# A change to a kernel

A Trainium2 kernel in raw Bass. Each change is traced through the code before it is run; then its result is given, and at the end why.

## The inputs

From the reference program:

~~~python
D_MODEL = 1024
BATCH = 1
SEQ = 256
DEPTH = 2
MEM_LEN = 256
EPS = 1e-6
Q_BLOCK = 128
A_HEADS = 8
A_QK_DIM = 64
A_V_DIM = 2 * A_QK_DIM
A_WIDTH = A_HEADS * A_V_DIM
B_WIDTH = D_MODEL // 2
CONV_W = 3
C_HEADS = 12
C_DIM = 128
C_WIDTH = C_HEADS * C_DIM
X_HEADS = 4
X_DIM = 128
X_WIDTH = X_HEADS * X_DIM
EVEN_MIX = A_WIDTH + B_WIDTH + X_WIDTH
ODD_MIX = C_WIDTH + X_WIDTH
EVEN_IN = 4 * A_WIDTH + 4 * B_WIDTH + 2 * X_WIDTH
ODD_IN = 4 * C_WIDTH + C_HEADS + 2 * X_WIDTH
N_EVEN = (DEPTH + 1) // 2
N_ODD = DEPTH // 2
HG_HEADS = 4
HG_DK = 128
HG_DV = 128
HG_WIDTH = HG_HEADS * HG_DK
HG_CHUNK = 32
CV_CH = D_MODEL - HG_HEADS * HG_DV
CV_K = 31
IN_COLS = 4 * HG_WIDTH + 2 * CV_CH
POOL_WINDOWS = (2, 4, 8, 16)
POOL_GROUPS = len(POOL_WINDOWS)
POOL_CH = D_MODEL // POOL_GROUPS
XA_HEADS = 4
XA_DH = D_MODEL // XA_HEADS
D_FF = -(-(8 * D_MODEL) // (3 * 256)) * 256
ALPHA = (2 * DEPTH) ** 0.25
BETA = (8 * DEPTH) ** -0.25
LN_EPS = 1e-5
RMS_EPS = 1e-6
def setup_inputs(seed=0):
    out = dict(first_inputs(seed))
    for name, value in second_inputs(seed + 1).items():
        if name != "x":
            out[name + "_2"] = value
    return out
def setup_inputs(seed=0):
    import zlib
    import numpy as np
    out = dict(_drawn_inputs(seed))
    spreads = {}
    factors = {'e_norm_g': 3.073,
     'e_a_q_norm_g': 8.0,
     'e_a_k_norm_g': 8.0,
     'e_a_out_norm_g': 7.713,
     'e_b_conv_b': 8.0,
     'e_x_q_norm_g': 8.0,
     'e_x_k_norm_g': 8.0,
     'e_mem_norm_g': 8.0,
     'o_norm_g': 8.0,
     'o_c_q_norm_g': 8.0,
     'o_c_k_norm_g': 8.0,
     'o_x_q_norm_g': 8.0,
     'o_x_k_norm_g': 8.0,
     'o_mem_norm_g': 8.0,
     'lb_param_2': 6.399,
     'mem_ln_g_2': 8.0,
     'mem_ln_b_2': 5.507,
     'hg_norm_g_2': 8.0,
     'cv_b_2': 64.0,
     'cv_ln_g_2': 200.0,
     'cv_ln_b_2': 200.0,
     'pool_scale_2': 8.0}
    for name, (base, spread) in spreads.items():
        noise = np.random.default_rng([zlib.crc32(name.encode()), seed]).standard_normal(out[name].shape)
        drawn = base * np.exp(spread * noise) if base else spread * noise
        out[name] = __import__('jax').numpy.asarray(drawn.astype(out[name].dtype))
    for name, factor in factors.items():
        out[name] = (out[name] * factor).astype(out[name].dtype)
    return out
~~~

## The kernel

This version passes the check below. Parts that the changes do not touch are left out, as marked.

~~~python
from contextlib import ExitStack
import numpy as np
import concourse.bass as bass
from concourse import mybir
F32 = mybir.dt.float32
F32R = mybir.dt.float32r
ALU = mybir.AluOpType
ACT = mybir.ActivationFunctionType
AX = mybir.AxisListType
P = 128
SEQ = 256
D = 1024
# ... lines 13 to 34 left out
UNIT0, BANK0 = {}, {}
_u = _k = 0
for _name, _kind, _n in PHASES:
    UNIT0[_name], BANK0[_name] = _u, _k
# ... lines 39 to 56 left out
HEADS = ([("A", h) for h in range(A_HEADS)] + [("X", h) for h in range(X_HEADS)]
# ... lines 58 to 69 left out
    phase, before, count, out_name = BESIDE[name]
# ... lines 71 to 81 left out
        return BANK0["e_beside"] + 2 * (hd // 4) + 2
    name, before, _, _ = BESIDE["o"]
    return BANK0[name] + before + 4 * (hd // 4) + 2
def z_unit(kind, hd):
    if kind in "AX":
        return BANK0["e_nat"] + 16
    name, before, _, _ = BESIDE["o"]
    z = hd // 2
    return BANK0[name] + before + (4 * (z // 2) + 2 + z % 2 if kind == "C" else C_HEADS + z) + 1
# ... lines 91 to 97 stand in the diff
    GCOL[_n] = _c
    _c += _r
for _n, _r in G2_ROWS:
    GCOL[_n] = _c
    _c += _r
G2_N = _c - 16
GCOL["cv_w"] = _c
G3_N = CV_K * 4
G_N = _c + G3_N
POWS = [("mem", 2), ("x", 2), ("mk_e", 8), ("aq", 32), ("ak", 32), ("xq_e", 8), ("h1", 2), ("mk_o", 8),
        ("cq", 24), ("ck_0", 16), ("ck_1", 8), ("xq_o", 8), ("mem2_0", 1), ("mem2_1", 1), ("hg", 8)]
# ... lines 109 to 111 left out
POW_AT, POW_N = {}, {}
_c = 0
for _i, (_n, _w) in enumerate(POWS):
    POW_AT[_n] = (_c, _w)
    POW_N[_n] = _i + 1
    _c += _w
POW_W = _c
TURNS = [("mem", 4), ("x", 4), ("h1", 4), ("h2", 4), ("mem2", 4), ("mix0", 4), ("xa0", 4), ("mix1", 4), ("xa1", 4)]
# ... lines 120 to 124 left out
def turned(name, groups=None):
    return TURN_AT[name] + (dict(TURNS)[name] if groups is None else groups)
# ... lines 127 to 145 left out
def build_program(nc, t, out):
    with ExitStack() as ctx:
        def sb(name, words, dt=F32):
            return ctx.enter_context(nc.sbuf_tensor(name, [P, words], dt))
        def sem(name):
            return ctx.enter_context(nc.semaphore(name))
# ... lines 152 to 158 left out
        nat = sb("nat", 14 * D)
        mkv = sb("mkv", 4 * D)
        att = sb("att", 4992)
        cst = sb("cst", C_N)
        gT = sb("gT", G_N)
        bc = sb("bc", 12)
        qs = sb("qs", 5)
        pow_in, pow_out = sb("pow_in", POW_W), sb("pow_out", POW_W)
# ... lines 167 to 171 left out
        bank = [ctx.enter_context(nc.psum_tensor(f"bank{i}", [P, 512], F32)) for i in range(8)]
# ... lines 173 to 187 left out
        def tv(ap):
            return ap.rearrange("p (k n) -> p k n", n=SEQ)
        hv = two(h[:, :], D)
        uh, ul, yh_, yl_ = tv(u_hi), tv(u_lo), tv(y_hi[:, :]), tv(y_lo[:, :])
        nrm = two(att[:, 0:2 * D], D)
        memA = tv(mkv[:, 2 * D:4 * D])
        MKT = tv(mkv[:, 0:D])
        MV = two(mkv[:, D:2 * D], 512)
        KT2 = tv(mkv[:, 0:2 * D])
        V2 = two(mkv[:, 2 * D:4 * D], D)
        def region(at, w):
            return two(nat[:, at:at + 2 * w], w)
        eQ, eK, eV, eZ = (region(2048 * i, D) for i in range(4))
        eXQ, eXZ = region(8192, 512), tv(nat[:, 9216:10240])
        eBH, eBC, eBB, eBZ = (tv(nat[:, 10240 + 1024 * i:11264 + 1024 * i]) for i in range(4))
        MKN = region(6144, 512)
        oQ, oK, oV = (region(3072 * i, 1536) for i in range(3))
        oZ = tv(nat[:, 9216:12288])
        oXQ, oXZ = region(12288, 512), tv(nat[:, 13312:14336])
        HA, HG, HQ, SF, SN = (tv(nat[:, 1024 * i:1024 * i + 1024]) for i in range(5))
        HV, GG = region(5120, 512), region(6144, 512)
        LF, HB, KT = (tv(nat[:, 7168 + 1024 * i:8192 + 1024 * i]) for i in range(3))
        KN, STM = region(0, 512), region(1024, 512)
        ON, SQ = region(3072, 512), region(4096, 512)
        STATE = nat[:, 10240:14336].rearrange("p (n w) -> p n w", w=512)
# ... lines 213 to 219 stand in the diff
        PSC = nat[:, 4096:5120]
        SG, HF = nat[:, 6144:7168], nat[:, 7168:8192]
        PM = nat[:, 8192:9728].rearrange("p (g n) -> p g n", n=384)
        PW = tv(nat[:, 9728:11776])
        PT_ = tv(att[:, 2 * D:4 * D])
        KT1 = tv(nat[:, 11776:13824])
        MLG, MLB = nat[:, 10240:11264], nat[:, 11264:12288]
        qk = [att[:, 512 * i:512 * i + 512] for i in range(2)]
        Sb = [att[:, 1024 + 768 * i:1792 + 768 * i] for i in range(2)]
        pT = [att[:, 2560 + 512 * i:3072 + 512 * i] for i in range(2)]
        ys = [att[:, 3584 + 512 * i:4096 + 512 * i] for i in range(2)]
        tp = att[:, 4608:4992]
        rows = nat[:, 13312:13696]
        msq = nat[:, 7168:8192]
# ... lines 234 to 250 left out
        lbs = small[:, 144:148]
        decay = small[:, 148:180]
        epsc = small[:, 180:181]
        w_landed = [sem("w_landed0"), sem("w_landed1")]
        hi_done, lo_done = sem("hi_done"), sem("lo_done")
        half_done, row0_done = sem("half_done"), sem("row0_done")
        bank_out = sem("bank_out")
        evacuated = sem("evacuated")
        x_in, cst_in, mem2_in = [sem("x_in0"), sem("x_in1")], sem("cst_in"), sem("mem2_in")
# ... lines 260 to 266 stand in the diff
        dve_step, act_step, pool_step = sem("dve_step"), sem("act_step"), sem("pool_step")
        gains_t, gains_ready = sem("gains_t"), sem("gains_ready")
        lam_sum, lam_exp = sem("lam_sum"), sem("lam_exp")
        nrm_ready = sem("nrm_ready")
        tT, tV, tL = sem("tT"), sem("tV"), sem("tL")
        memG_v, memG_ready = sem("memG_v"), sem("memG_ready")
        memA_in, ln_done, mem_ln_in = sem("memA_in"), sem("ln_done"), sem("mem_ln_in")
        mkn_ready, mk_t, mk_ready = sem("mkn_ready"), sem("mk_t"), sem("mk_ready")
        conv_ready, conv_hi, conv_lo = sem("conv_ready"), sem("conv_hi"), sem("conv_lo")
        qk_ready = sem("qk_ready")
        gate_ready = sem("gate_ready")
        h_ready = sem("h_ready")
        cf_split, cf_mm, cf_act, cf_dve, cum_mm, cum_ready = (
            sem(n) for n in ("cf_split", "cf_mm", "cf_act", "cf_dve", "cum_mm", "cum_ready"))
# ... lines 281 to 289 stand in the diff
        lb_exp, lb_sub = sem("lb_exp"), sem("lb_sub")
        h_split = sem("h_split")
        gate_part, gate_on, up_part, up_sum = (sem(n) for n in ("gate_part", "gate_on", "up_part", "up_sum"))
        pm_mm, pm_ev, pm_out, pw_scaled = sem("pm_mm"), sem("pm_ev"), sem("pm_out"), sem("pw_scaled")
        stored = sem("stored")
        block = ctx.enter_context(nc.Block())
        @block.sync
        def _(sp):
# ... lines 298 to 368 left out
            def row(r0, c, src, width=P):
                sp.dma_start(rows[r0:r0 + src.shape[0], c:c + width], src).then_inc(rows2_in, 16)
            row(0, P, t["e_b_conv_w"][0].rearrange("w (k p) -> (w k) p", p=P))
            row(12, P, t["e_b_conv_b"][0].rearrange("(k p) -> k p", p=P))
            for i, name in enumerate(("cv_b_2", "cv_ln_g_2", "cv_ln_b_2")):
                row(16 + 4 * i, P, t[name][0].rearrange("(k p) -> k p", p=P))
            row(28, P, t["lb_param_2"].rearrange("w (k p) -> (w k) p", p=P))
            for i, name in enumerate(("e_a_q_norm_g", "e_a_k_norm_g")):
                row(40 + i, P, t[name], 64)
                row(40 + i, P + 64, t[name], 64)
            for i, name in enumerate(("e_x_q_norm_g", "e_x_k_norm_g", "o_c_q_norm_g", "o_c_k_norm_g",
                                      "o_x_q_norm_g", "o_x_k_norm_g")):
                row(42 + i, P, t[name])
# ... lines 382 to 387 stand in the diff
            load(1, False, 4, t["e_w_mem_kv"][0][512:1024, 512:1024].rearrange("(k p) n -> p k n", p=P))
            w = t["e_w_in"][0]
            u = pairs(4, w, 0, 8)
            u = pairs(u, w, 6144, 2)
            u = pairs(u, w, 3072, 4)
            u = k8(u, w, 6656, 2)
            u = pairs(u, w, 2048, 4)
            u = k8(u, w, 4096, 8)
# ... lines 396 to 406 left out
            u = UNIT0["ab_t"]
# ... lines 408 to 432 left out
        def _(pe):
# ... lines 434 to 438 left out
            def k8_unit(slot, bk, xh, xl, wait_lo, wait_bank, fresh=None, between=None):
                for half in range(2):
                    if fresh is not None:
                        pe.wait_ge(tL, fresh[half])
# ... lines 443 to 445 left out
                    if half == 0 and wait_bank is not None:
                        pe.wait_ge(evacuated, wait_bank)
# ... lines 448 to 454 left out
            def row_unit(slot, part, banks, xh, xl, wait_lo, wait_bank, fresh=None, between=None):
                for half in range(2):
                    if fresh is not None:
                        pe.wait_ge(tL, fresh[half])
# ... lines 459 to 461 left out
                    for m in range(2):
                        if part == 0 and half == 0 and wait_bank is not None:
                            pe.wait_ge(evacuated, wait_bank + m)
# ... lines 465 to 500 left out
            def down_unit(slot, kt, wait_lo, first, last, banks=DOWN, wait_bank=None, between=None):
# ... lines 502 to 515 left out
                for half in range(2):
# ... lines 517 to 519 left out
                    for m in range(2):
                        xs = slice(P * m, P * m + P)
                        for n in range(2):
                            at = 2048 * slot + 1024 * half + 512 * n
                            if wait_bank is not None and half == 0 and m == 1 and n == 1:
                                pe.wait_ge(evacuated, wait_bank)
# ... lines 526 to 535 left out
            def turn_pairs(src, count, banks=(6, 7)):
                for _ in range(count):
                    n = turn_n[0]
                    turn_n[0] += 1
                    if n >= 4:
                        pe.wait_ge(tL, n - 1)
# ... lines 542 to 547 left out
            def turn_tile(src, m):
                for kh in range(2):
                    n = turn_n[0]
                    turn_n[0] += 1
                    pe.wait_ge(tL, n - 3)
# ... lines 553 to 572 left out
            def turn_mk(n):
                pe.wait_ge(mkn_ready, n)
                pe.wait_ge(tL, turn_n[0])
# ... lines 576 to 580 left out
            def st_turn_qk(g):
# ... lines 582 to 584 left out
                if hd == 0:
                    pe.wait_ge(qk_ready, {"A": 1, "X": 2, "C": 3, "Y": 5}[kind])
# ... lines 587 to 600 left out
            def st_scores(g):
# ... lines 602 to 605 left out
                if kind == "G":
                    pe.wait_ge(evacuated, BANK0["xq0" if g < 32 else "xq1"] + hd + 1)
                if kind in "XY" and hd == 0:
                    pe.wait_ge(mk_ready, 1 if kind == "X" else 2)
# ... lines 610 to 623 left out
                elif kind == "C":
                    b = bank[SC[pr]]
                    row = pick[0:12, hd:hd + 1].to_broadcast([12, P])
# ... lines 627 to 656 left out
            def st_values(g):
# ... lines 658 to 674 left out
                if kind in "AC" and hd % 2 == 0:
                    pe.wait_ge(evacuated, v_unit(kind, hd))
# ... lines 677 to 696 left out
            def attention(name):
                lo, hi = PASS[name]
                for s in range(lo, hi + LAG):
# ... lines 700 to 711 left out
                    elif kind == "DN":
                        if j == 0:
                            pe.wait_ge(evacuated, BANK0[phase] + before + count)
# ... lines 715 to 743 left out
            def ffn(name, layer):
# ... lines 745 to 754 left out
                def gate_up(off, lo_w, ev_w, up_w, fresh=None):
                    for half in range(2):
                        if fresh is not None:
                            pe.wait_ge(tL, fresh[half])
                        pe.wait_ge(lo_done, lo_w + half)
                        if half == 0:
                            pe.wait_ge(evacuated, ev_w)
# ... lines 762 to 779 left out
                def gate_up_tiles(lo_w, ev_w, up_w, fresh, between):
                    slots = (base % 2, (base + 1) % 2)
                    banks = ((0, 1), (6, 7))
                    pe.wait_ge(tL, fresh[0])
                    pe.wait_ge(evacuated, ev_w)
# ... lines 785 to 791 left out
                    pe.wait_ge(tL, fresh[1])
# ... lines 793 to 851 left out
                down_unit(u % 2, 2 * ((FFN_STEPS - 1) % 2), 2 * u + 1, False, True)
            pe.wait_ge(id_in, 16)
            pe.wait_ge(mrow_in, 16)
            pe.transpose(bank[5][:, 0:8], rows[0:8, 0:P], ident[0:8, 0:8]).then_inc(gains_t, 1)
            for m in range(2):
                pe.wait_ge(mem_in[m], 16)
            turn_pairs(nrm, 4, (6, 7, 2, 3))
            pe.wait_ge(rows_in, 16)
# ... lines 860 to 866 stand in the diff
            row_of("e_kv", 2, yh_, yl_)
            pe.wait_ge(nrm_ready, 2)
            pe.wait_ge(memA_in, 4)
            turn_pairs(nrm, 2)
            row_of("e_kv", 3, yh_, yl_, between=lambda: turn_pairs(nrm, 2))
            row_phase("e_nat", uh, ul, 4, fresh=tuple(turned("x", n + 1) for n in range(4)))
            turn_mk(1)
            row_phase("e_nat", uh, ul, 10, 4)
# ... lines 875 to 883 left out
            row_phase("o_kv", yh_, yl_, 2, 2)
            row_phase("o_nat", uh, ul, 6, fresh=tuple(turned("h1", n + 1) for n in range(4)))
# ... lines 886 to 889 left out
            for m in range(2):
                for k in range(8):
                    xs = slice(P * m, P * m + P)
# ... lines 893 to 926 left out
            def key_turn():
                pe.wait_ge(hg_k, 1)
# ... lines 929 to 931 left out
                mm.then_inc(hg_tr, 1)
            def chunk_scores():
# ... lines 934 to 937 left out
                mm.then_inc(hg_st, 1)
            def state_part(n):
                if n == 0:
                    pe.wait_ge(hg_kn, 1)
                    pe.wait_ge(evacuated, BANK0["ab_nat"] + 2)
                if n >= 2:
                    pe.wait_ge(hg_s, n - 1)
# ... lines 945 to 948 left out
                mm.then_inc(hg_ds, 1)
            def chunk_out(m):
                pe.wait_ge(hg_sm, 2)
# ... lines 952 to 954 left out
                for j in range(4):
# ... lines 956 to 958 left out
                    pe.wait_ge(hg_s, n)
# ... lines 960 to 963 left out
                mm.then_inc(hg_o, 1)
            def out_turn():
                pe.wait_ge(hg_y, 1)
# ... lines 967 to 970 left out
                mm.then_inc(hg_yt, 1)
# ... lines 972 to 991 left out
            pe.wait_ge(tL, turned("mem2"))
# ... lines 993 to 1000 left out
            pe.wait_ge(hg_sm, 2)
# ... lines 1002 to 1052 left out
        def _(act):
            steps = [0]
            def mark(ins):
                ins.then_inc(act_step, 1)
                steps[0] += 1
            def hi(slot, half, landed, free):
# ... lines 1059 to 1063 left out
                act.activation(w_hi[:, at:at + 1024], w_raw[:, at:at + 1024], ACT.Copy).then_inc(hi_done, 1)
            def step(u, evac, kappa, i=None, between=None, after=None, b=None):
                v = u + 2
                i_land, i_half = (16 * i, 4 * i) if i is not None else (0, 0)
                live = i is not None or v < UNITS
                if live:
                    hi(v % 2, 0, i_land + 16 * (v // 2 + 1), i_half + (2 * u + 1))
                if between is not None:
                    between()
                act.wait_ge(half_done, i_half + (2 * u + 2))
                if evac is not None:
                    evac(kappa % 2 if b is None else b)
                if after is not None:
                    after()
                if live:
                    hi(v % 2, 1, i_land + 16 * (v // 2 + 1), i_half + (2 * u + 2))
# ... lines 1080 to 1086 left out
            def copy_out(dst, col, func=ACT.Copy):
                def go(b):
                    act.activation(dst(col), two(bank[b][:, :], SEQ), func).then_inc(evacuated, 1)
                return go
# ... lines 1091 to 1105 left out
            def row_out(dst, col, func=ACT.Copy):
                def go(m, b):
                    to = dst[:, m, 512 * col:512 * col + 512] if isinstance(col, int) else dst[:, m, bass.ds(512 * col, 512)]
                    act.activation(to, bank[b][:, :], func).then_inc(evacuated, 1)
                return go
            def scaled_out(dst):
                at = POW_AT["mem"][0]
                def go(m, b):
                    act.activation(dst[:, m, :], bank[b][:, :], ACT.Copy, scale=pow_out[:, at + m:at + m + 1])\
                        .then_inc(evacuated, 1)
# ... lines 1116 to 1150 left out
            def t_dst(r):
                return lambda c: r[:, bass.ds(2 * c, 2), :] if not isinstance(c, int) else r[:, 2 * c:2 * c + 2, :]
            hi_n = [0]
            def turned_hi(dh, g, count, banks=(6, 7)):
                for _ in range(count):
# ... lines 1156 to 1158 left out
                    for j in range(2):
                        k = 2 * (n % 4) + j
                        ins = act.activation(dh[:, k, :], bank[banks[n % len(banks)]][:, SEQ * j:SEQ * j + SEQ], ACT.Copy,
                                             scale=gT[:, g + k:g + k + 1])
                    ins.then_inc(tV, 1)
            def tile_hi(dh, m, k0=0):
                for kh in range(2):
# ... lines 1166 to 1168 left out
                    act.activation(dh[:, k0 + 4 * kh:k0 + 4 * kh + 4, P * m:P * m + P], two(bank[TURN_BANKS[n % 4]][:, :], P),
                                   ACT.Copy).then_inc(tV, 1)
# ... lines 1171 to 1180 left out
            def mem_gain(k, col):
                act.activation(yh_[:, k, :], memA[:, k, :], ACT.Copy, scale=gT[:, col + k:col + k + 1]).then_inc(memG_v, 1)
            def mk_gain(n, col):
                act.wait_ge(mk_t, n)
                for j in range(2):
                    ins = act.activation(MKT[:, 2 * j:2 * j + 2, :], tv(bank[6 + j][:, :]), ACT.Copy,
                                         scale=gT[:, col:col + 1])
# ... lines 1188 to 1190 left out
            def st_qk(g):
# ... lines 1192 to 1199 left out
                if kind in "AC":
                    kg = GCOL["ak" if kind == "A" else "ck"]
                    ins = act.activation(qk[g % 2][:, SEQ:512], bank[TRB][:, SEQ:512], ACT.Copy,
                                         scale=gT[:, kg:kg + 1])
                ins.then_inc(a_qk, 1)
            def st_exp(g):
# ... lines 1206 to 1222 left out
                else:
                    for m in range(2):
                        cs = slice(SEQ * m, SEQ * m + SEQ)
                        ins = act.activation(Sb[p][:, cs], bank[SC[p]][:, cs], ACT.Exp, bias=nmax[p][:, m:m + 1],
                                             accum_out=rsum[p][:, m:m + 1])
                ins.then_inc(a_ex, 1)
            def st_copy_p(g):
# ... lines 1230 to 1233 left out
                act.activation(pT[g % 2][:, 0:n], bank[PTB][:, 0:n], ACT.Copy).then_inc(a_pe, 1)
            def st_square(g):
# ... lines 1236 to 1240 left out
                for m in range(2):
                    if m == 1 or g > 0:
                        act.wait_ge(act_step, steps[0])
                    ins = act.activation(tp[:, 256:384], bank[OB][:, P * m:P * m + P], ACT.Square,
                                         accum_out=ssq[g % 2][:, m:m + 1])
# ... lines 1246 to 1248 left out
            def st_y_hi(g):
# ... lines 1250 to 1260 left out
                act.activation(y_hi[:, SEQ * k0:SEQ * (k0 + n)], src[:, 0:SEQ * n], ACT.Copy,
                               scale=qs[:, 4:5] if kind == "A" else 1.0).then_inc(a_yh, 1)
# ... lines 1263 to 1290 left out
            def cross(layer):
                q, o, g = f"xq{layer}", f"xo{layer}", PASS[f"x{layer}"][0]
                def query(j, between=None, after=None):
                    def scaled(b):
                        act.activation(XQT[:, 2 * j:2 * j + 2, :], tv(bank[b][:, :]), ACT.Copy,
                                       scale=float(SEQ) ** -0.5).then_inc(evacuated, 1)
# ... lines 1297 to 1314 left out
            def ffn(name, layer):
# ... lines 1316 to 1322 left out
                def gate(par, count):
                    act.wait_ge(evacuated, kb - hs + count)
# ... lines 1325 to 1360 left out
            act.dma_start(rows[32:40, 0:P], t["e_norm_g"][0].rearrange("(k p) -> k p", p=P)).then_inc(rows_in, 16)
            act.wait_ge(gains_t, 1)
            act.activation(gT[:, 0:8], bank[5][:, 0:8], ACT.Copy).then_inc(gains_ready, 1)
# ... lines 1364 to 1371 left out
            for n, b in enumerate((6, 7, 2, 3)):
                act.wait_ge(tL, n + 1)
                act.activation(memA[:, 2 * n:2 * n + 2, :], tv(bank[b][:, :]), ACT.Copy).then_inc(memA_in, 1)
            act.wait_ge(gains_t, 2)
            act.activation(gT[:, 8:16], bank[4][:, 0:8], ACT.Copy).then_inc(gains_ready, 1)
# ... lines 1377 to 1381 left out
            act.activation(gT[:, 16:G_N], bank[5][:, 0:G_N - 16], ACT.Copy).then_inc(gains_ready, 1)
# ... lines 1383 to 1403 left out
            act.activation(yh_[:, 8:12, :], eBC, ACT.Copy).then_inc(conv_hi, 1)
# ... lines 1405 to 1411 left out
            kv_beside_turn("o_kv", "o_norm_g")
            kv_rest("o_kv")
            row_stream("o_nat", 0, 6, oQ)
            mk_gain(2, GCOL["oxk"])
# ... lines 1416 to 1423 left out
            for j in range(OUT_TAIL, 7):
                step(UNIT0["o_out"] + j, None, None)
            for m in range(2):
                tile_hi(uh, m)
            step(UNIT0["o_out"] + 7, None, None)
            step(UNIT0["ab_t"], copy_out(t_dst(HA), 0), BANK0["ab_t"])
            def gate_out():
                act.wait_ge(half_done, 2 * UNIT0["ab_t"] + 4)
                copy_out(t_dst(HG), 0, ACT.Sigmoid)((BANK0["ab_t"] + 1) % 2)
            turn_step(UNIT0["ab_t"] + 1, lambda: tile_hi(yh_, 0, 8), gate_out, lambda: tile_hi(yh_, 1, 8))
            step(UNIT0["ab_t"] + 2, copy_out(t_dst(HA), 1), BANK0["ab_t"] + 2)
            step(UNIT0["ab_t"] + 3, copy_out(t_dst(HG), 1, ACT.Sigmoid), BANK0["ab_t"] + 3)
            for j in range(2):
                def forget(b, j=j):
                    act.activation(SF[:, 2 * j:2 * j + 2, :], tv(bank[b][:, :]), ACT.Sigmoid)
                    act.activation(SN[:, 2 * j:2 * j + 2, :], tv(bank[b][:, :]), ACT.Sigmoid,
                                   scale=-1.0).then_inc(evacuated, 1)
                step(UNIT0["ab_t"] + 4 + j, forget, BANK0["ab_t"] + 4 + j)
            act.wait_ge(hg_f, 1)
            act.wait_ge(evacuated, BANK0["ab_t"] + 6)
            for f in range(4):
                ins = act.activation(LF[:, f, :], SF[:, f, :], ACT.Ln, scale=oml[:, f:f + 1], bias=lb[:, f:f + 1])
            ins.then_inc(hg_ln, 1)
            step(UNIT0["ab_t"] + 6, copy_out(t_dst(HQ), 0), BANK0["ab_t"] + 6)
            act.wait_ge(hg_b, 1)
            act.activation(SF, HB, ACT.Exp)
# ... lines 1450 to 1460 stand in the diff
                    ins = act.activation(DIAG[i % 2][:, P * f:P * f + P], ident, ACT.Copy, scale=gT[:, w:w + 1])
                ins.then_inc(diag_ready, 1)
            def keys_out():
                act.wait_ge(hg_tr, 1)
                for m in range(2):
                    ins = act.activation(KN[:, m, :], bank[2 + m][:, :], ACT.Copy)
                ins.then_inc(hg_kn, 1)
# ... lines 1468 to 1477 stand in the diff
            row_of("ab_nat", 1, row_out(HV, 0), keys_out)
            for i in range(CV_PE):
                diagonals(i)
            row_of("ab_nat", 2, None)
            row_of("ab_nat", 3, row_out(GG, 0, ACT.Silu))
            among("xk0", 0, copy_out(t_dst(KT2), 0))
            among("xk0", 1, copy_out(t_dst(KT2), 1), lambda: chunk_out(0))
            among("xk0", 2, copy_out(t_dst(KT2), 2), lambda: chunk_out(1))
            among("xk0", 3, copy_out(t_dst(KT2), 3))
# ... lines 1487 to 1489 left out
            def deviation():
                act.wait_ge(cv_var, 1)
                act.activation(CR, bank[7][:, 0:SEQ], ACT.Sqrt, bias=epsc, scale=1.0 / B_W).then_inc(cv_sd, 1)
            row_of("xv0", 3, row_out(V2, 1), deviation)
            for f in range(4):
                act.wait_ge(cv_x, f + 1)
                g, b = GCOL["cv_ln_g_2"] + f, GCOL["cv_ln_b_2"] + f
                act.activation(CA[:, f, :], CA[:, f, :], ACT.Silu, scale=gT[:, g:g + 1], bias=gT[:, b:b + 1])\
                    .then_inc(cv_v, 1)
            for j in range(4):
                step(UNIT0["ab_out"] + j, None, None)
            for layer in range(2):
                if layer == 1:
                    row_stream("xv1", 0, 2, V2)
                    for c in range(4):
                        act.wait_ge(pm_mm, c + 1)
                        act.activation(PT_[:, 2 * c:2 * c + 2, :], tv(bank[2 + c][:, :]), ACT.Copy).then_inc(pm_ev, 1)
                    row_of("xv1", 2, None)
                    row_turn("xv1", 3, row_out(V2, 1), lambda: tile_hi(uh, 0), lambda: tile_hi(uh, 1))
                else:
                    beside_norm("xk1a", t_dst(KT1))
                cross(layer)
                if layer == 0:
                    beside_norm("xk1b", t_dst(KT1[:, 4:8, :]))
# ... lines 1514 to 1518 left out
        def _(pool):
# ... lines 1520 to 1523 left out
            def power(name):
                at, w = POW_AT[name]
                pool.wait_ge(pow_asked, POW_N[name])
                pool.tensor_tensor(pow_out[:, at:at + w], pow_in[:, at:at + w], mhalf[:, 0:w], ALU.pow)\
                    .then_inc(pow_done, 1)
            power("mem")
            pool.dma_start(bc[:, :], t["o_c_forget_b"].to_broadcast([P, 12])).then_inc(bc_in, 16)
            pool.dma_start(tp[:, 0:256], t["e_a_lambda"].rearrange("l a b -> l (a b)").to_broadcast([P, 256]))\
                .then_inc(lam_in, 16)
            for name in ("x", "mk_e", "aq", "ak", "xq_e"):
                power(name)
            for g in range(A_HEADS):
                pool.wait_ge(a_sq, g + 1)
                pool.tensor_scalar(ssq[g % 2], ssq[g % 2], 1.0 / P, EPS, ALU.mult, ALU.add).then_inc(pool_step, 1)
# ... lines 1538 to 1540 left out
            pool.dma_start(cf_raw.rearrange("p (k n) -> p k n", n=12),
                           t["o_w_in"][0][:, 6144:6156].rearrange("(k p) n -> p k n", p=P)).then_inc(cf_in, 16)
            for name in ("h1", "mk_o", "cq", "ck_0", "ck_1", "xq_o"):
                power(name)
            for n, (ap, name) in enumerate(((MLG, "mem_ln_g_2"), (MLB, "mem_ln_b_2"))):
                pool.wait_ge(a_yl, 24 + n)
                pool.dma_start(ap, t[name].rearrange("(a d) -> a d", a=1).to_broadcast([P, D])).then_inc(mem_ln_in, 16)
            pool.wait_ge(a_yl, 28)
            pool.dma_start(two(att[:, 0:2 * D], D), t["mem_2"][0].rearrange("(m p) n -> p m n", p=P))\
# ... lines 1550 to 1557 stand in the diff
            behind = {"xa0": ("xq0", 2), "ffn0": ("ffn0", 4), "xa1": ("xq1", 2), "ffn1": ("ffn1", 4)}
            def ln_rows(i, g, b):
                if i:
                    pool.wait_ge(ln_done, 2 * i)
                if LNS[i] in behind:
                    after_unit(*behind[LNS[i]])
                pool.dma_start(LNG, g.to_broadcast([P, D])).then_inc(ln_in, 16)
                pool.dma_start(LNB, b.to_broadcast([P, D])).then_inc(ln_in, 16)
            def row_of(name, layer):
                return t[name][layer:layer + 1, :]
            pool.wait_ge(hg_yl, 1)
            for i, name in enumerate(LNS):
                what = {"mix": "mix", "xa0": "xa", "xa1": "xa", "ffn": "ffn"}[name[:3]]
                ln_rows(i, row_of(f"ln_{what}_g_2", int(name[-1])), row_of(f"ln_{what}_b_2", int(name[-1])))
                if name == "ffn0":
# ... lines 1573 to 1577 left out
                    pool.dma_start(PSC, t["pool_scale_2"].to_broadcast([P, D])).then_inc(pool_in, 16)
# ... lines 1579 to 1581 left out
        def _(v):
            steps = [0]
            def mark(ins):
                ins.then_inc(dve_step, 1)
                steps[0] += 1
            def wait_own():
                v.wait_ge(dve_step, steps[0])
# ... lines 1589 to 1591 left out
            def lo(slot, half, ready):
                v.wait_ge(hi_done, ready)
                at = 2048 * slot + 1024 * half
                v.tensor_tensor(w_lo[:, at:at + 1024], w_raw[:, at:at + 1024],
                                w_hi[:, at:at + 1024].bitcast(F32), ALU.subtract).then_inc(lo_done, 1)
# ... lines 1597 to 1686 left out
            def turned_lo(dh, dl, g, count, banks=(6, 7)):
                for _ in range(count):
# ... lines 1689 to 1696 left out
                    ins.then_inc(tL, 1)
            def tile_lo(dh, dl, m, k0=0):
                for kh in range(2):
# ... lines 1700 to 1703 left out
                    v.tensor_tensor(dl[:, ks, ts], two(bank[TURN_BANKS[n % 4]][:, :], P), dh[:, ks, ts].bitcast(F32),
                                    ALU.subtract).then_inc(tL, 1)
            def mem_lo(k, n):
                g = GCOL["o_mem_norm_g"] + k
                v.wait_ge(memG_v, n + 1)
                v.scalar_tensor_tensor(yl_[:, k, :], memA[:, k, :], gT[:, g:g + 1], yh_[:, k, :].bitcast(F32),
                                       ALU.mult, ALU.subtract).then_inc(memG_ready, 1)
# ... lines 1711 to 1726 left out
            def lo_of(u, half):
                lo(u % 2, half, 2 * u + 1 + half)
# ... lines 1729 to 1802 left out
            def st_y(g):
# ... lines 1804 to 1806 left out
                v.wait_ge(evacuated, z_unit(kind, hd))
# ... lines 1808 to 1824 left out
            def st_y_lo(g):
# ... lines 1826 to 1829 left out
                if kind == "A":
                    v.scalar_tensor_tensor(y_lo[:, s], bank[YTB][:, 0:SEQ], qs[:, 4:5], y_hi[:, s].bitcast(F32),
                                           ALU.mult, ALU.subtract).then_inc(a_yl, 1)
                    return
                src = bank[OB] if kind == "G" else ys[g % 2]
                v.tensor_tensor(y_lo[:, s], src[:, 0:SEQ * n], y_hi[:, s].bitcast(F32), ALU.subtract).then_inc(a_yl, 1)
            def gated_conv(part):
                cw, cb = GCOL["e_b_conv_w"], GCOL["e_b_conv_b"]
                if part == 0:
                    v.wait_ge(evacuated, BANK0["e_beside"] + 10)
# ... lines 1840 to 1852 left out
                else:
                    v.wait_ge(evacuated, BANK0["e_beside"] + 12)
# ... lines 1855 to 1858 left out
            def attention(name):
                lo_, hi_ = PASS[name]
                for s in range(lo_, hi_ + LAG):
# ... lines 1862 to 1872 left out
                    if name == "o" and s == lo_:
                        v.wait_ge(evacuated, BANK0[phase] + before)
# ... lines 1875 to 1882 left out
            def cross(layer):
                q, o, g = UNIT0[f"xq{layer}"], UNIT0[f"xo{layer}"], PASS[f"x{layer}"][0]
                def two_ahead(u, h=None):
                    lo_of(u + 2, 0)
                    if h is not None and h < 4:
                        st_combine(g + h)
                    if h is not None and h >= 2:
                        st_y_lo(g + h - 2)
                    lo_of(u + 2, 1)
# ... lines 1892 to 1902 left out
            def ffn(name, layer):
# ... lines 1904 to 1910 left out
                def gate_in(par, count):
                    v.wait_ge(gate_part, count)
                    both(SG, par, (0, 1)).then_inc(evacuated, 1)
# ... lines 1914 to 1957 left out
            def finish_hidden(par, count, to=None):
# ... lines 1959 to 1964 left out
                v.tensor_tensor(y_lo[:, s], f, y_hi[:, s].bitcast(F32), ALU.subtract).then_inc(h_split, 1)
# ... lines 1966 to 1978 left out
            v.wait_ge(lam_in, 16)
# ... lines 1980 to 2021 left out
            v.wait_ge(evacuated, 2)
# ... lines 2023 to 2028 left out
            v.wait_ge(evacuated, kb + 4)
# ... lines 2030 to 2033 left out
            v.wait_ge(evacuated, kb + 8)
# ... lines 2035 to 2039 left out
            v.wait_ge(evacuated, kb + 10)
# ... lines 2041 to 2046 left out
            v.tensor_tensor(yl_[:, 8:12, :], eBC, yh_[:, 8:12, :].bitcast(F32), ALU.subtract).then_inc(conv_lo, 1)
# ... lines 2048 to 2066 left out
            v.wait_ge(evacuated, BANK0["o_kv"] + 2)
# ... lines 2068 to 2073 left out
            v.tensor_tensor(cf_lo[:, :], cf_raw, cf_hi[:, :].bitcast(F32), ALU.subtract).then_inc(cf_split, 1)
            stream("o_nat", 0, 6)
            kb = BANK0["o_nat"]
            v.wait_ge(evacuated, kb + 6)
# ... lines 2078 to 2081 left out
            v.wait_ge(evacuated, kb + 10)
            head_norm(oK[:, :, 0:1024], att[:, 0:2048], 8, P, "ck_0")
            v.wait_ge(cf_mm, 1)
            v.wait_ge(bc_in, 16)
# ... lines 2086 to 2097 left out
            v.tensor_tensor(cfl, cft, cfl, ALU.subtract).then_inc(cf_dve, 1)
# ... lines 2099 to 2101 left out
            v.wait_ge(evacuated, kb + 12)
# ... lines 2103 to 2116 left out
                tile_ask(nrm, "mem2", m)
# ... lines 2118 to 2126 left out
            for m in range(2):
                norm_tile(nrm, "mem2", m, MLG, MLB).then_inc(nrm_ready, 1)
            stream("ab_t", 0, 1)
            lo_of(UNIT0["ab_t"] + 3, 0)
            for m in range(2):
                tile_lo(yh_, yl_, m, 8)
            lo_of(UNIT0["ab_t"] + 3, 1)
            def up(g):
                v.wait_ge(evacuated, BANK0["ab_t"] + 2 * g + 2)
                wait_own()
                fs = slice(2 * g, 2 * g + 2)
                mark(v.tensor_tensor(UP[:, fs, 30:], HA[:, fs, :], HG[:, fs, :], ALU.mult))
                done(up_ready)
            tap, tap_step = [0, 0], [0, 0, 0, 0]
            def taps(g, n):
                for _ in range(n):
                    k = tap[g]
                    if k >= CV_K - CV_PE:
                        return
                    tap[g] += 1
                    for f in (2 * g, 2 * g + 1):
                        wcol = GCOL["cv_w"] + 4 * k + f
                        ws = gT[:, wcol:wcol + 1]
                        if k == 0:
                            b = GCOL["cv_b_2"] + f
                            mark(v.tensor_scalar(CA[:, f, :], UP[:, f, 0:SEQ], ws, gT[:, b:b + 1], ALU.mult, ALU.add))
                        else:
                            v.wait_ge(dve_step, tap_step[f])
                            mark(v.scalar_tensor_tensor(CA[:, f, :], UP[:, f, k:k + SEQ], ws, CA[:, f, :],
                                                        ALU.mult, ALU.add))
                        tap_step[f] = steps[0]
            def two_ahead(u, first=None, second=None):
                lo_of(u + 2, 0)
                if first is not None:
                    first()
                lo_of(u + 2, 1)
                if second is not None:
                    second()
            def scans():
                v.wait_ge(hg_ln, 1)
# ... lines 2167 to 2183 stand in the diff
                hm = cst[:, C_HG:C_HG + P].rearrange("p (a b) -> p a b", a=1).to_broadcast([P, 4, P])
                for m in range(2):
                    v.tensor_tensor(STM[:, m, :].rearrange("p (a b) -> p a b", b=P),
                                    bank[4 + m][:, :].rearrange("p (a b) -> p a b", b=P), hm, ALU.mult).then_inc(hg_sm, 1)
            def state(n):
                v.wait_ge(hg_ds, n + 1)
                b = bank[6 + n % 2]
                if n == 0:
                    v.tensor_copy(STATE[:, 1, :], b[:, :]).then_inc(hg_s, 1)
                    return
                v.wait_ge(hg_s, n)
                for f in range(4):
                    s = slice(P * f, P * f + P)
# ... lines 2197 to 2218 stand in the diff
                wait_own()
# ... lines 2220 to 2229 stand in the diff
                wait_own()
                for j in range(2):
                    mark(v.tensor_tensor(CA[:, 2 * j:2 * j + 2, :], CA[:, 2 * j:2 * j + 2, :], tv(bank[4 + j][:, :]), ALU.add))
                done(conv_ready)
            tu, nu, ku, vu = (UNIT0[n] for n in ("ab_t", "ab_nat", "xk0", "xv0"))
            mark(v.memset(UP, 0.0))
            up(0)
            taps(0, 2)
            two_ahead(tu + 2, lambda: taps(0, 2))
            taps(0, 1)
            two_ahead(tu + 3, lambda: taps(0, 2))
            up(1)
# ... lines 2242 to 2253 stand in the diff
            two_ahead(nu + 1, lambda: taps(0, 1))
            masked_scores()
            state(0)
            lo_of(nu + 4, 0)
            taps(0, 2)
            state(1)
            lo_of(nu + 4, 1)
            taps(1, 2)
            state(2)
            lo_of(nu + 5, 0)
            taps(0, 2)
            state(3)
            lo_of(nu + 5, 1)
            taps(1, 2)
            state(4)
            lo_of(ku + 2, 0)
# ... lines 2270 to 2281 stand in the diff
            taps(0, 2)
            two_ahead(vu, lambda: taps(1, 4))
            taps(0, 2)
            lo_of(vu + 3, 0)
            y_low()
            taps(0, CV_K)
            lo_of(vu + 3, 1)
            taps(1, CV_K)
            conv_sum()
# ... lines 2291 to 2294 left out
            mark(v.tensor_tensor(CA, CA, CR.rearrange("p (a b) -> p a b", a=1).to_broadcast([P, 4, SEQ]), ALU.subtract))
# ... lines 2296 to 2306 left out
            mark(v.tensor_copy(yh_[:, 4:8, :], CA))
            wait_own()
            v.tensor_tensor(yl_[:, 4:8, :], CA, yh_[:, 4:8, :].bitcast(F32), ALU.subtract).then_inc(conv_lo, 1)
# ... lines 2310 to 2379 left out
~~~

## The check

Each version is built for the chip and then run in the instruction-level simulator with its race detector on. The run must end, and the outputs must be finite and agree with the reference within bounds. A version can fail by a data race, a semaphore race, a deadlock, NaN or inf, wrong values, a read of memory that it has not written, or a refusal by the build. The simulator fills memory that was never written with NaN and refuses most reads of bytes that still belong to an earlier tile.

## Change 1, to the kernel above

~~~diff
--- before.py
+++ after.py
@@ -91,7 +91,7 @@
 G1_ROWS = [("e_mem_norm_g", 8), ("e_norm_g", 8)]
 G2_ROWS = [("e_b_conv_w", 12), ("e_b_conv_b", 4), ("cv_b_2", 4), ("cv_ln_g_2", 4), ("cv_ln_b_2", 4),
            ("lb_param_2", 12), ("aq", 1), ("ak", 1), ("exq", 1), ("exk", 1), ("cq", 1), ("ck", 1),
-           ("oxq", 1), ("oxk", 1), ("ag", 1), ("o_norm_g", 8), ("o_mem_norm_g", 8)]
+           ("oxq", 1), ("oxk", 1), ("ag", 1), ("o_norm_g", 8), ("o_mem_norm_g", 8), ("hg_norm_g_2", 4)]
 GCOL = {}
 _c = 0
 for _n, _r in G1_ROWS:
@@ -213,7 +213,6 @@
         UP = att[:, 0:4 * (SEQ + 30)].rearrange("p (k n) -> p k n", n=SEQ + 30)
         CA, CS = tv(att[:, 1152:2176]), tv(att[:, 2176:3200])
         CR = att[:, 3200:3456]
-        HGB = att[:, 3456:3968]
         DIAG = [att[:, 3968 + 512 * i:4480 + 512 * i] for i in range(2)]
         LNG, LNB = nat[:, 0:D], nat[:, D:2 * D]
         XQT = tv(nat[:, 2048:4096])
@@ -260,7 +259,7 @@
         mem_in, id_in = [sem("mem_in0"), sem("mem_in1")], sem("id_in")
         rows2_in, ff_a, ff_b = sem("rows2_in"), sem("ff_a"), sem("ff_b")
         mrow_in, first_in = sem("mrow_in"), sem("first_in")
-        rows_in, bc_in, lam_in, hgb_in = sem("rows_in"), sem("bc_in"), sem("lam_in"), sem("hgb_in")
+        rows_in, bc_in, lam_in = sem("rows_in"), sem("bc_in"), sem("lam_in")
         cf_in, pool_in, ln_in = sem("cf_in"), sem("pool_in"), sem("ln_in")
         init_done = sem("init_done")
         pow_asked, pow_done = sem("pow_asked"), sem("pow_done")
@@ -281,9 +280,9 @@
         a_tr, a_qk, a_sc, a_mx, a_ex, a_pn, a_pt, a_pe, a_pv, a_sq, a_rp, a_yn, a_yt, a_yh, a_yl = (
             sem(n) for n in ("a_tr", "a_qk", "a_sc", "a_mx", "a_ex", "a_pn", "a_pt", "a_pe", "a_pv",
                              "a_sq", "a_rp", "a_yn", "a_yt", "a_yh", "a_yl"))
-        hg_f, hg_ln, hg_b, hg_e, hg_k, hg_tr, hg_kn, hg_st, hg_sm, hg_ds, hg_s, hg_o, hg_on, hg_y, hg_yt, \
+        hg_f, hg_ln, hg_b, hg_e, hg_k, hg_tr, hg_kn, hg_st, hg_sm, hg_ds, hg_s, hg_o, hg_on, hg_sq, hg_y, hg_yt, \
             hg_yh, hg_yl = (sem("hg_" + n) for n in ("f", "ln", "b", "e", "k", "tr", "kn", "st", "sm", "ds",
-                                                      "s", "o", "on", "y", "yt", "yh", "yl"))
+                                                      "s", "o", "on", "sq", "y", "yt", "yh", "yl"))
         cv_mu, cv_c, cv_var, cv_sd, cv_x, cv_v = (sem("cv_" + n) for n in ("mu", "c", "var", "sd", "x", "v"))
         up_ready = sem("up_ready")
         diag_ready, diag_used = sem("diag_ready"), sem("diag_used")
@@ -382,6 +381,7 @@
             row(48, P, t["e_a_out_norm_g"])
             for i, name in enumerate(("o_norm_g", "o_mem_norm_g")):
                 row(49 + 8 * i, P, t[name][0].rearrange("(k p) -> k p", p=P))
+            row(65, P, t["hg_norm_g_2"][0].rearrange("(k p) -> k p", p=P))
             row(0, 2 * P, t["cv_w_2"][0].rearrange("w o (k p) -> (w o k) p", p=P))
             load(0, False, 2, t["e_w_mem_kv"][0][0:512, 512:1024].rearrange("(k p) n -> p k n", p=P))
             sp.dma_start(hv[:, 1], t["x"][0][P:SEQ, :]).then_inc(x_in[1], 16)
@@ -860,7 +860,7 @@
             pe.transpose(bank[4][:, 0:8], rows[32:40, 0:P], ident[32:40, 32:40]).then_inc(gains_t, 1)
             for j in range(2):
                 row_of("e_kv", j, yh_, yl_, fresh=(turned("mem", 2 * j + 1), turned("mem", 2 * j + 2)))
-            pe.wait_ge(rows2_in, 16 * 20)
+            pe.wait_ge(rows2_in, 16 * 21)
             pe.transpose(bank[5][:, 0:G2_N], rows[0:G2_N, P:2 * P], ident[0:G2_N, 0:G2_N])
             pe.transpose(bank[5][:, G2_N:G2_N + G3_N], rows[0:G3_N, 2 * P:384], ident[0:G3_N, 0:G3_N])\
                 .then_inc(gains_t, 1)
@@ -1450,11 +1450,11 @@
             act.activation(KT, HB, ACT.Exp, scale=-1.0)
             act.activation(decay, HB.rearrange("p k (n c) -> p (k n) c", c=HG_CHUNK)[:, :, HG_CHUNK - 1], ACT.Exp)\
                 .then_inc(hg_e, 1)
+            step(UNIT0["ab_t"] + 7, copy_out(t_dst(HQ), 1), BANK0["ab_t"] + 7)
             for f in range(4):
                 ins = act.activation(SN[:, f, :], SN[:, f, :], ACT.Copy, scale=oml[:, f:f + 1])
             act.wait_ge(hg_b, 2)
             act.activation(LF, LF, ACT.Exp).then_inc(hg_e, 1)
-            step(UNIT0["ab_t"] + 7, copy_out(t_dst(HQ), 1), BANK0["ab_t"] + 7)
             def diagonals(i):
                 for f in range(4):
                     w = GCOL["cv_w"] + 4 * (CV_K - CV_PE + i) + f
@@ -1468,10 +1468,17 @@
             def chunk_out(m):
                 act.wait_ge(hg_o, m + 1)
                 act.activation(ON[:, m, :], bank[2 + m][:, :], ACT.Copy).then_inc(hg_on, 1)
+                at = POW_AT["hg"][0] + 4 * m
+                for f in range(4):
+                    fs = slice(P * f, P * f + P)
+                    ins = act.activation(SQ[:, m, fs], bank[2 + m][:, fs], ACT.Square, accum_out=pow_in[:, at + f:at + f + 1])
+                ins.then_inc(hg_sq, 1)
             def y_hi_out():
                 act.wait_ge(hg_yt, 1)
-                for j in range(2):
-                    act.activation(yh_[:, 2 * j:2 * j + 2, :], tv(bank[2 + j][:, :]), ACT.Copy).then_inc(hg_yh, 1)
+                for f in range(4):
+                    g = GCOL["hg_norm_g_2"] + f
+                    act.activation(yh_[:, f, :], bank[2 + f // 2][:, SEQ * (f % 2):SEQ * (f % 2) + SEQ], ACT.Copy,
+                                   scale=gT[:, g:g + 1]).then_inc(hg_yh, 1)
             def among(phase, j, evac, between=None, after=None):
                 step(UNIT0[phase] + j, evac, BANK0[phase] + j, between=between, after=after)
             row_of("ab_nat", 0, None)
@@ -1550,8 +1557,6 @@
                 .then_inc(mem2_in, 16)
             power("mem2_0")
             power("mem2_1")
-            pool.wait_ge(tL, turned("mem2"))
-            pool.dma_start(HGB, t["hg_norm_g_2"].to_broadcast([P, 512])).then_inc(hgb_in, 16)
             power("hg")
             def after_unit(name, j):
                 pool.wait_ge(half_done, 2 * (UNIT0[name] + j) + 2)
@@ -2167,17 +2172,19 @@
                 for f in range(4):
                     mark(v.tensor_tensor_scan(HB[:, f, :], cst[:, C_SCAN:C_SCAN + SEQ], LF[:, f, :], 0.0, ALU.mult, ALU.add))
                 done(hg_b)
+            def chunk_rest():
                 hb4 = HB.rearrange("p k (n c) -> p (k n) c", c=HG_CHUNK)
                 lf4 = LF.rearrange("p k (n c) -> p (k n) c", c=HG_CHUNK)
                 mark(v.tensor_tensor(lf4, hb4[:, :, HG_CHUNK - 1:HG_CHUNK].to_broadcast([P, 32, HG_CHUNK]), hb4,
                                      ALU.subtract))
                 done(hg_b)
             def decayed():
+                v.wait_ge(hg_e, 1)
+                v.wait_ge(evacuated, BANK0["ab_t"] + 8)
+                mark(v.tensor_tensor(HQ, HQ, SF, ALU.mult))
                 v.wait_ge(hg_e, 2)
                 mark(v.tensor_tensor(LF, LF, SN, ALU.mult))
                 mark(v.tensor_tensor(KT, KT, SN, ALU.mult))
-                v.wait_ge(evacuated, BANK0["ab_t"] + 8)
-                mark(v.tensor_tensor(HQ, HQ, SF, ALU.mult))
                 done(hg_k)
             def masked_scores():
                 v.wait_ge(hg_st, 1)
@@ -2197,22 +2204,16 @@
                     ins = v.scalar_tensor_tensor(STATE[:, n + 1, s], STATE[:, n, s], decay[:, 8 * f + n:8 * f + n + 1],
                                                  b[:, s], ALU.mult, ALU.add)
                 ins.then_inc(hg_s, 1)
-            def gate_scale():
-                v.wait_ge(hgb_in, 16)
-                v.wait_ge(evacuated, BANK0["ab_nat"] + 4)
-                mark(v.tensor_tensor(GG, GG, HGB.rearrange("p (a b) -> p a b", a=1).to_broadcast([P, 2, 512]), ALU.mult))
             hg_at, hg_w = POW_AT["hg"]
             def out_squares():
-                v.wait_ge(hg_on, 2)
-                mark(v.tensor_tensor(SQ, ON, ON, ALU.mult))
-                wait_own()
+                v.wait_ge(hg_sq, 2)
                 o = pow_in[:, hg_at:hg_at + hg_w]
-                mark(v.tensor_reduce(o, nat[:, 4096:5120].rearrange("p (a b) -> p a b", b=P), AX.X, ALU.add))
-                wait_own()
                 mark(v.tensor_scalar(o, o, 1.0 / P, EPS, ALU.mult, ALU.add))
                 ask("hg")
             def out_norm():
                 v.wait_ge(pow_done, POW_N["hg"])
+                v.wait_ge(hg_on, 2)
+                v.wait_ge(evacuated, BANK0["ab_nat"] + 4)
                 on3 = nat[:, 3072:4096].rearrange("p (a b) -> p a b", b=P)
                 r3 = pow_out[:, hg_at:hg_at + hg_w].rearrange("p (a b) -> p a b", b=1).to_broadcast([P, 8, P])
                 mark(v.tensor_tensor(on3, on3, r3, ALU.mult))
@@ -2220,10 +2221,11 @@
                 mark(v.tensor_tensor(ON, ON, GG, ALU.mult))
                 done(hg_y)
             def y_low():
-                v.wait_ge(hg_yh, 2)
-                for j in range(2):
-                    ins = v.tensor_tensor(yl_[:, 2 * j:2 * j + 2, :], tv(bank[2 + j][:, :]),
-                                          yh_[:, 2 * j:2 * j + 2, :].bitcast(F32), ALU.subtract)
+                for f in range(4):
+                    g = GCOL["hg_norm_g_2"] + f
+                    v.wait_ge(hg_yh, 2 * (f // 2) + 2)
+                    ins = v.scalar_tensor_tensor(yl_[:, f, :], bank[2 + f // 2][:, SEQ * (f % 2):SEQ * (f % 2) + SEQ],
+                                                 gT[:, g:g + 1], yh_[:, f, :].bitcast(F32), ALU.mult, ALU.subtract)
                 ins.then_inc(hg_yl, 1)
             def conv_sum():
                 v.wait_ge(diag_used, CV_PE)
@@ -2242,12 +2244,15 @@
             two_ahead(tu + 4, lambda: taps(1, 2))
             taps(1, 2)
             two_ahead(tu + 5, lambda: taps(1, 2))
-            taps(1, 2)
             scans()
-            two_ahead(tu + 6, lambda: taps(1, 1))
+            lo_of(tu + 8, 0)
+            chunk_rest()
+            lo_of(tu + 8, 1)
+            taps(1, 3)
+            lo_of(tu + 9, 0)
             taps(0, 1)
+            lo_of(tu + 9, 1)
             decayed()
-            two_ahead(tu + 7)
             taps(1, 2)
             two_ahead(nu, lambda: taps(0, 2))
             taps(1, 2)
@@ -2270,12 +2275,11 @@
             taps(0, 2)
             state(5)
             lo_of(ku + 2, 1)
-            gate_scale()
-            taps(1, 1)
+            taps(1, 4)
             state(6)
             two_ahead(ku + 1, lambda: taps(0, 3), lambda: taps(1, 3))
-            two_ahead(ku + 2, lambda: taps(0, 4), lambda: taps(1, 3))
-            out_squares()
+            two_ahead(ku + 2, lambda: taps(0, 4), out_squares)
+            taps(1, 3)
             lo_of(ku + 5, 0)
             out_norm()
             lo_of(ku + 5, 1)
~~~

### Trace

1. The hunks in order.
- `G2_ROWS` gains `("hg_norm_g_2", 4)`: moves `G2_N`, `GCOL["cv_w"]`, `G_N`.
- `HGB` and `hgb_in` removed; `hg_sq` added.
- SP: new `row(65, P, ...)` on `rows2_in`; PE waits `16 * 21`.
- ACT: the `ab_t + 7` step moves above the `SN` scaling and the second Exp.
- ACT `chunk_out`: four Squares of `bank[2 + m]` into `SQ`, `accum_out` into `pow_in`, incrementing `hg_sq`.
- ACT `y_hi_out`: four scaled copies, four increments of `hg_yh`.
- Pool: the `tL` wait and the `HGB` DMA removed.
- DVE: `scans` split into `scans` and `chunk_rest`; `decayed` reordered; `gate_scale` removed; `out_squares` shrunk; two waits added to `out_norm`; `y_low` scaled; the main order rearranged.

2. Gain rows. G2 offsets: 12+4+4+4+4 = 28, +12 = 40, nine single rows give 49, +8+8 = 65. So `hg_norm_g_2` occupies rows 65 to 68, matching `row(65, ...)`, and `G2_N` = 69, `GCOL` = 81, `GCOL["cv_w"]` = 85, `G_N` = 85+124 = 209. `bank[5]` holds 193 columns of 512. The `row` calls number 2+3+1+4+6+1+2+1+1 = 21, so the wait of 336 is the full total, which only all 21 landed DMAs reach. The source has 512 elements, giving [4, 128]. `gT[:, 16:G_N]` is written by the ACT copy long before, and DVE already reads later columns of that copy in `taps`.

3. Is the moved gain the same value? Before: ON·r·(silu·g), g along the free axis of 512. After `out_turn`, `yh_[:, f, :]` has channel 128f+p on partition p, and `gT[p, 81+f]` = g[128f+p]. Bank layout: the old copy took `tv(bank[2+j])` into tiles 2j, 2j+1; the new one reads `bank[2 + f//2]` at `SEQ*(f%2)`: f=0 bank 2 column 0, f=1 bank 2 column 256, f=3 bank 3 column 256. The low part is bank·g − hi, the form of `mem_lo`. Values agree.

4. Can ACT and DVE share a bank in `y_hi_out`/`y_low`? The Trainium skill ("PSUM — Partial Sum Buffer") states that two engines in one bank collide even as readers. DVE f=0,1 wait `hg_yh` ≥ 2, when both ACT reads of bank 2 have completed; ACT is then in bank 3. f=2,3 wait ≥ 4. One engine increments `hg_yh`, total 4.

5. Is the moved ACT step a deadlock? `step(ab_t+7)` runs `hi` for unit tu+9 half 0, waits `half_done` 2(tu+7)+2, evacuates, then `hi` half 1. PE needs the low parts of unit tu+7, issued by `two_ahead(tu + 5)` before `scans()`. ACT reaches the step after `hg_b` ≥ 1, given by `scans`. DVE then issues `lo_of(tu+8, 0)`, whose `hi` comes from step tu+6, which precedes ACT's `hg_b` wait; `chunk_rest`; `lo_of(tu+8, 1)`; `lo_of(tu+9, 0/1)`, needing step tu+7's two `hi`, which need PE's unit tu+7. ACT's `hg_b` ≥ 2 follows and needs `chunk_rest`, already issued. `decayed` needs `hg_e` 1, `evacuated` +8, `hg_e` 2, all produced without later DVE work. The `lo` order tu+8, tu+9, nu+2 is unchanged, so `lo_done` counts hold.

6. `chunk_rest` reads `HB` and overwrites `LF` after the scans. The body of `done` is left out; in the old code this instruction followed `done(hg_b)` directly, so the wait protecting it lay at or before that call, and an engine wait stays valid for later instructions. ACT's reads of `LF` wait `hg_b` ≥ 2; its Ln write precedes `hg_ln`.

7. `decayed`. `HQ*SF`: `SF` is rewritten by the Exp issued before the `hg_e` increment on `decay`; `HQ` halves end with evacuation +8. Both are waited. `LF*SN` and `KT*SN` follow `hg_e` ≥ 2, carried by the last ACT instruction after the `SN` scalings. ACT's in-place `SN` scaling is covered by `evacuated` +6.

8. New ACT writes to `SQ` = nat[4096:5120], the bytes of `SN`. The last access to `SN` is DVE's multiply, under `done(hg_k)`. PE `key_turn` waits `hg_k`, ACT `keys_out` waits `hg_tr` and precedes `chunk_out` in ACT's program. The chain closes. m=0 writes words 0–511, m=1 words 512–1023, the four slices disjoint, so no write-after-write among the Squares. `SQ` is never read again; the `ON` copy beside them writes other bytes.

9. `accum_out` columns: `at + f` with m=0 giving 0–3, m=1 giving 4–7 of the eight `hg` columns; `on3` splits 1024 words as a = 4m+f, the same order. The operand form, PSUM in, SBUF out, [P,1] fp32 accumulator, appears in `st_square`. Does the accumulator add to unwritten `pow_in`? The Trainium skill ("ScalarE activation tables") says the sum forms in the engine's accumulator, and `rsum`/`ssq` are rewritten each trip without any printed clearing. DVE reads after `hg_sq` ≥ 2.

10. The sharpest question: ACT now reads banks 2 and 3 after `hg_on` has been incremented. Who writes those banks next? PE `chunk_out(1)` writes bank 3 while ACT squares bank 2: different banks, as the ACT source `bank[2 + m]` shows. `out_turn` writes both after `pe.wait_ge(hg_y, 1)`; `hg_y` comes from `out_norm`, after `pow_done`, after `ask("hg")`, after `hg_sq` ≥ 2. That closes it. Streamed units evacuate from `kappa % 2`, banks 0 and 1. Parts of PE lines 945–970 are left out; a further writer gated on `hg_on` is not shown.

11. Removed waits. `gate_scale` carried `evacuated` ≥ ab_nat+4 and `out_squares` carried `hg_on` ≥ 2; both reappear in `out_norm`, before `ON` and `GG` are read. `hgb_in` has no remaining user. Pool's `tL` wait guarded the `HGB` write into `att`; the next Pool action, `power("hg")`, waits `pow_asked`, and the LN DMAs wait `hg_yl`.

12. Is `out_squares` placed where it can block? It follows `lo_of(ku+4, 1)`, as before; only `taps(1, 3)` swapped behind it. ACT's `chunk_out(1)` sits in step ku+2 after `hi` of ku+4 half 0 and before half 1, so `hg_sq` = 2 is issued before the `hi_done` DVE has just waited on. Tap counts change, but `taps(g, CV_K)` finishes both groups, and each tap after the first (k = 0) waits `tap_step[f]`. `ask` presumably waits for the `tensor_scalar`; that tail is unchanged.

13. Weighing. No fault is found in the printed lines: counts match, no cycle forms, values agree. The riskiest new access is the Square read of banks 2 and 3 after `hg_on`, closed by `v.wait_ge(hg_sq, 2)` through to `pe.wait_ge(hg_y, 1)`; next is the `SQ` write over `SN`, closed by `act.wait_ge(hg_tr, 1)`. A data race from unprinted PE lines is the residual risk. The version is expected to pass.

Verdict before the run: it passes the check (chance of passing: 80 in 100).

### Result

The version passed the check. It also gave the right result on a Trainium2 chip.

## Why change 1 passed

A near version failed with a data race:

~~~text
PsumBankConflict: PSUM bank conflict (core 0): DVE READ(bank2) and the earlier Activation READ(bank2) both use PSUM bank 2, partitions 0-31, and nothing orders them: the earlier instruction is Activation instruction #571 and engine DVE is only synchronized with Activation instructions through #570.
Prior Instruction I-8672 : ACT Activation out=[dt.float32r@y_hi_set+256:[[4096, 128], [1, 256]]] in=[dt.float32@bank2_set+256:[[512, 128], [1, 256]], 0, dt.float32@gT_set+82:[[209, 128], [1, 1]], 0] func=ActivationFunctionType.Copy  update:S[hg_yh]++1
[cut]
~~~

From that version to this one:

~~~diff
--- before.py
+++ after.py
@@ -2224,5 +2224,5 @@
                 for f in range(4):
                     g = GCOL["hg_norm_g_2"] + f
-                    v.wait_ge(hg_yh, f + 1)
+                    v.wait_ge(hg_yh, 2 * (f // 2) + 2)
                     ins = v.scalar_tensor_tensor(yl_[:, f, :], bank[2 + f // 2][:, SEQ * (f % 2):SEQ * (f % 2) + SEQ],
                                                  gT[:, g:g + 1], yh_[:, f, :].bitcast(F32), ALU.mult, ALU.subtract)
~~~

The change holds because every new PSUM read is ordered by bank, not by column. The tightest place is the pair `y_hi_out` / `y_low`. ScalarE now makes four copies, f = 0, 1 from bank 2 and f = 2, 3 from bank 3, each incrementing `hg_yh`. VectorE reads the same banks behind `v.wait_ge(hg_yh, 2 * (f // 2) + 2)`, which gives 2, 2, 4, 4. It enters a bank only after both ScalarE reads of that bank have completed.

The near version waited `f + 1`. That covers the data dependence on `yh_[:, f, :]`, but lets VectorE read bank 2 at count 1 while the f = 1 copy is unordered. The message names that copy: I-8672 reads `bank2_set+256`, scales by `gT_set+82` (81 + 1), and is #571, while DVE was synchronized through #570. The DVE read is f = 0: it alone waited for count 1, since f = 1 waited for count 2, which includes that copy.

The rule comes from the message and agrees with the Trainium skill, "PSUM — Partial Sum Buffer": two engines in one bank and quadrant collide, reads against reads and disjoint columns included, and readers mostly get wrong data. The near version on a chip: not run. Before the change, `v.wait_ge(hg_yh, 2)` followed both whole-bank copies.

The trace in hindsight. Step 4 decided it: waits of 2 and 4 keep VectorE out of the bank ScalarE is reading, the very line the near version lacked. The message's `gT_set+82` and row length 209 confirm step 2's 81 and 209. Steps 5 (the waits inside `hi` and the PE units), 6 (`done`), 10 (PE writers of banks 2 and 3) and 12 ("presumably", `ask`) rested on left-out lines; step 9 argued from the existing `rsum`/`ssq` use. The pass settles them: the detector found no unordered writer of banks 2 and 3, no deadlock arose, and the accumulator columns gave right values, also in the chip run.

To carry over. When one whole-bank PSUM evacuation is split into several instructions with an increment each, recount the other engine's wait so that it covers the last access to that bank, not only the slice it depends on. Two engines reading different columns of one bank on the same partitions still conflict.
